# A change to a kernel

A Trainium2 kernel in raw Bass. Each change is traced through the code before it is run; then its result is given, and at the end why.

## The inputs

From the reference program:

~~~python
D_MODEL = 1024
BATCH = 1
SEQ = 512
DEPTH = 1
DEC_BATCH = 1
DEC_SEQ = 512
PAST_LEN = 128
MEM_LEN = 256
MLA_HEADS = 8
QK_NOPE_DIM = 64
QK_ROPE_DIM = 32
V_HEAD_DIM = 64
Q_LORA_RANK = 384
KV_LORA_RANK = 256
MLA_WIDTH = MLA_HEADS * V_HEAD_DIM
FNET_GROUPS = 4
FNET_GROUP_DIM = 128
FNET_WIDTH = FNET_GROUPS * FNET_GROUP_DIM
MIX_WIDTH = MLA_WIDTH + FNET_WIDTH
IN_WIDTH = Q_LORA_RANK + KV_LORA_RANK + QK_ROPE_DIM + FNET_WIDTH
XATTN_HEADS = 4
XATTN_HEAD_DIM = D_MODEL // XATTN_HEADS
D_FF = -(-8 * D_MODEL // (3 * 256)) * 256
ROPE_BASE = 10000.0
Q_BLOCK = 128
NORM_EPS = 1e-6
kernel_name = "hymba_mla_fnet_memory_encoder"
_drawn_inputs = setup_inputs
def setup_inputs(seed: int = 0) -> dict:
    key = jax.random.key(seed)
    ks = jax.random.split(key, 24)
    f32 = jnp.float32
    def w(k, shape, fan_in):
        return jax.random.normal(k, shape, f32) * (fan_in ** -0.5)
    def gain(k, shape):
        return 1.0 + 0.01 * jax.random.normal(k, shape, f32)
    L = DEPTH
    return {
        "x_prompt": jax.random.normal(ks[0], (BATCH, SEQ, D_MODEL), f32),
        "x_sample": jax.random.normal(ks[1], (DEC_BATCH, DEC_SEQ, D_MODEL), f32),
        "mem_prompt": jax.random.normal(ks[2], (BATCH, MEM_LEN, D_MODEL), f32),
        "mem_sample": jax.random.normal(ks[3], (DEC_BATCH, MEM_LEN, D_MODEL), f32),
        "ln_mix_g": gain(ks[4], (L, D_MODEL)),
        "w_in": w(ks[5], (L, D_MODEL, IN_WIDTH), D_MODEL),
        "q_norm_g": gain(ks[6], (L, Q_LORA_RANK)),
        "w_uq": w(ks[7], (L, Q_LORA_RANK, MLA_HEADS * (QK_NOPE_DIM + QK_ROPE_DIM)), Q_LORA_RANK),
        "kv_norm_g": gain(ks[8], (L, KV_LORA_RANK)),
        "w_ukv": w(ks[9], (L, KV_LORA_RANK, MLA_HEADS * (QK_NOPE_DIM + V_HEAD_DIM)), KV_LORA_RANK),
        "w_fnet": w(ks[10], (L, FNET_GROUPS, FNET_GROUP_DIM, FNET_GROUP_DIM), FNET_GROUP_DIM),
        "w_out": w(ks[11], (L, MIX_WIDTH, D_MODEL), MIX_WIDTH),
        "ln_x_g": gain(ks[12], (L, D_MODEL)),
        "mem_norm_g": gain(ks[13], (L, D_MODEL)),
        "w_xq": w(ks[14], (L, D_MODEL, D_MODEL), D_MODEL),
        "w_xkv": w(ks[15], (L, D_MODEL, 2 * D_MODEL), D_MODEL),
        "w_xo": w(ks[16], (L, D_MODEL, D_MODEL), D_MODEL),
        "ln_ffn_g": gain(ks[17], (L, D_MODEL)),
        "w_gate_up": w(ks[18], (L, D_MODEL, 2 * D_FF), D_MODEL),
        "w_down": w(ks[19], (L, D_FF, D_MODEL), D_FF),
        "final_norm_g": gain(ks[20], (D_MODEL,)),
    }
def setup_inputs(seed=0):
    import zlib
    import numpy as np
    out = dict(_drawn_inputs(seed))
    spreads = {}
    factors = {'ln_mix_g': 8.0,
     'q_norm_g': 8.0,
     'kv_norm_g': 8.0,
     'ln_x_g': 8.0,
     'mem_norm_g': 8.0,
     'ln_ffn_g': 8.0,
     'final_norm_g': 5.908}
    for name, (base, spread) in spreads.items():
        noise = np.random.default_rng([zlib.crc32(name.encode()), seed]).standard_normal(out[name].shape)
        drawn = base * np.exp(spread * noise) if base else spread * noise
        out[name] = __import__('jax').numpy.asarray(drawn.astype(out[name].dtype))
    for name, factor in factors.items():
        out[name] = (out[name] * factor).astype(out[name].dtype)
    return out
~~~

## The kernel

This version passes the check below. Parts that the changes do not touch are left out, as marked.

~~~python
from contextlib import ExitStack
import numpy as np
import concourse.bass as bass
from concourse import mybir
F32 = mybir.dt.float32
F32R = mybir.dt.float32r
ALU = mybir.AluOpType
ACT = mybir.ActivationFunctionType
AX = mybir.AxisListType
ds = bass.ds
P = 128
BANK = 512
BANKS = 8
# ... lines 14 to 16 left out
    def __init__(self, sem, per, bias=0):
        self.sem, self.per, self.bias = sem, per, bias
    def at(self, g, n):
        return self.bias + g * self.per + n
# ... lines 21 to 37 left out
def build(nc, x, mem, tables, ln_pair, w_in, q_norm_g, w_uq, kv_norm_g, w_ukv, w_fnet, w_out, ln_x_g,
          mem_norm_g, w_xq, w_xkv, w_xo, w_gate_up, w_down, final_norm_g, y):
    G, S, D = x.shape
    M = mem.shape[1]
    QR, KR = w_uq.shape[0], w_ukv.shape[0]
    FG, FD = w_fnet.shape[0], w_fnet.shape[1]
    FW = FG * FD
    ROPE = w_in.shape[1] - QR - KR - FW
    HALF = ROPE // 2
    HEADS = 8
    DQ = w_uq.shape[1] // HEADS
# ... lines 49 to 54 left out
    T = S // P
    MT = M // P
    KD = D // P
    ZW = QR + KR + ROPE
    ZP = ZW // 2
    CQ, CK = QR // P, KR // P
    QP = HEADS * DQ // 2
    PAIRS = HEADS // 2
# ... lines 63 to 65 left out
    assert (T, FG, DV, ROOT, KD) == (4, 4, 64, T, 8) and DKV == P and FD == P and CHUNKS % 2 == 1
    OUT_ROWS = [(k + PAIRS) % KD for k in range(KD)]
    tiles, pass_end = [], {}
# ... lines 69 to 82 stand in the diff
    for name, count, product in order:
        TEN[name] = tenancies
        tenancies += count
        if product:
            weight, nk, col, n = product
# ... lines 88 to 99 left out
    with ctx:
        nc_base = (nc.sbuf_base + 63) // 64 * 64
        K = 1024
        def at(name, kb, shape, dt=F32):
            return nc.alloc_sbuf_tensor_at(name, shape, dt, offset=nc_base + int(kb * K))
        def sem(name):
            return ctx.enter_context(nc.semaphore(name))
# ... lines 107 to 113 left out
        dft_hi = at("dft_hi", 70, [P, 2, 4, P], F32R)
        dft_lo = at("dft_lo", 74, [P, 2, 4, P], F32R)
        cw_hi = at("cw_hi", 78, [P, FG, 2, P], F32R)
        cw_lo = at("cw_lo", 82, [P, FG, 2, P], F32R)
        act_hi = at("act_hi", 86, [P, KD, S], F32R)
        act_lo = at("act_lo", 102, [P, KD, S], F32R)
        R = 118
        dft_raw = at("dft_raw", R + 77, [P, 2, 4, P])
        chan_raw = at("chan_raw", R + 81, [P, 2, P])
        fnet_raw = at("fnet_raw", R + 82, [P, FG, P])
# ... lines 124 to 144 stand in the diff
        k_st = at("k_st", R + 28.5, [P, T, DQ])
        q_st = at("q_st", R + 30, [P, T, DQ])
        v_st = at("v_st", R + 32, [P, 2, T, 2 * DV], F32R)
        qt_hi = at("qt_hi", R + 36, [P, 2, S], F32R)
        qt_lo = at("qt_lo", R + 40, [P, 2, S], F32R)
        kt_hi = at("kt_hi", R + 80, [P, 2, S], F32R)
        kt_lo = at("kt_lo", R + 84, [P, 2, S], F32R)
        prob = at("prob", R + 44, [P, 2, T, S])
# ... lines 153 to 160 left out
        qx_hi = at("qx_hi", R + 32, [P, KD, S], F32R)
# ... lines 162 to 165 left out
        h2_tok = at("h2_tok", R + 44, [P, 2, D])
        m_tok = at("m_tok", R + 64, [P, MT, D])
# ... lines 168 to 183 left out
        ps = ctx.enter_context(nc.psum_tensor("ps", [P, BANKS, BANK], F32))
# ... lines 185 to 188 left out
        rowmax = stats[:, 32:40]
# ... lines 190 to 196 left out
        psum_full = Count(sem("psum_full"), tenancies, 8)
        psum_free = Count(sem("psum_free"), tenancies, 1)
# ... lines 199 to 217 left out
        hi_done = Count(sem("hi_done"), 0)
# ... lines 219 to 223 left out
        fodd_hi = Count(sem("fodd_hi"), FG)
        f_ready = Count(sem("f_ready"), FG)
        c_normed = Count(sem("c_normed"), 2 * T)
        krot = Count(sem("krot"), 6)
        qrot = Count(sem("qrot"), 6 * 2)
        staged = Count(sem("staged"), 2 * HEADS)
# ... lines 230 to 262 left out
        xo_free = Count(sem("xo_free"), 2 * XH)
# ... lines 264 to 272 stand in the diff
        scale = float(DQ) ** -0.5
        xscale = float(XD) ** -0.5
        def wait_tile_used(eng, g, w):
            if w in pass_end:
                eng.wait_ge(psum_full.sem, psum_full.at(g, pass_end[w]))
# ... lines 278 to 282 left out
        def ffn_used(eng, r, m):
# ... lines 284 to 298 left out
            else:
                eng.wait_ge(psum_full.sem, psum_full.at(G, first + (16 if j == 9 else 24) + r * 48))
        def swiglu_parts(i, chunk0, ten0):
# ... lines 302 to 316 stand in the diff
        @block.sync
        def _(sp):
# ... lines 319 to 351 left out
            def load_ffn(n, slot, src, shape3):
                sp.wait_ge(w_ready.sem, w_ready.at(G, n - RING + 1))
                dst = w_raw[:, slot, :]
                if shape3:
                    dst = dst.rearrange("p (s f) -> p s f", s=2)
# ... lines 357 to 382 left out
        def _(pool):
            pool.sem_inc(w_ready.sem, w_ready.bias)
            pool.sem_inc(y_ready.sem, y_ready.bias)
            def sub(out, whole, hi):
                return nc.gpsimd.tensor_tensor(out, whole, hi.bitcast(F32), ALU.subtract)
            def weight_lo(g, w):
                n = tiles[w % NW].shape[1]
# ... lines 390 to 398 stand in the diff
            sub(dft_lo[:], dft_raw[:], dft_hi[:]).then_inc(dft_ready, 1)
            for w in range(RING):
# ... lines 401 to 408 stand in the diff
                cos, sin = rope[:, 0], rope[:, 1]
                for i, (u, v) in enumerate(((a, cos), (b, sin), (b, cos), (a, sin))):
                    nc.gpsimd.tensor_tensor(k_rot[:, i], u, v, ALU.mult).then_inc(krot.sem, 1)
# ... lines 412 to 427 left out
            def head_out(g, h, pair, j, staging):
# ... lines 429 to 433 left out
                    pool.wait_ge(vs_ready.sem, vs_ready.at(g, min(h + 2, HEADS)))
# ... lines 435 to 454 stand in the diff
                        stage(g, h + 3)
# ... lines 456 to 486 left out
        def _(act):
            def copy(out, in_):
                return nc.scalar.activation(out, in_, ACT.Copy)
# ... lines 490 to 496 left out
            def weights_hi(g, name, start=0, stop=None):
                nk = next(p[1] for m, _, p in order if m == name)
                for w in range(W[name] + start, W[name] + (nk if stop is None else stop)):
                    wait_tile_used(act, g, w)
                    weight_hi(g, w + RING)
            def square(g, n, src, junk, col, width):
                if n is not None:
                    act.wait_ge(squares.sem, squares.at(g, n))
                return nc.scalar.activation(junk, src, ACT.Square, scale=float(width) ** -0.5,
                                            accum_out=mean_sq[:, col:col + 1]).then_inc(squares.sem, 1)
            def root(g, n, start, cols):
                act.wait_ge(squares.sem, squares.at(g, n))
                nc.scalar.activation(std[:, start:start + cols], mean_sq[:, start:start + cols], ACT.Sqrt,
                                     bias=eps[:, 0:1]).then_inc(stds.sem, 1)
            def hi_out(g, ten, out, in_):
                act.wait_ge(psum_full.sem, psum_full.at(g, ten + 1))
                copy(out, in_).then_inc(hi_done.sem, 1)
            def bank(ten, n=BANK):
                return ps[:, ten % BANKS, 0:n]
            def tile4(ten):
                return bank(ten).rearrange("p (a b) -> p a b", b=P)
            def transposed_hi(g, name, t, dst, i=None):
                for j in range(2):
                    ten = TEN[name] + (2 * t if i is None else 0) + j
                    hi_out(g, ten, dst[:, 4 * j:4 * j + 4, (t if i is None else i) * P:((t if i is None else i) + 1) * P],
                           tile4(ten))
            def head_qk(g, h, slot):
                for j, dst in enumerate((qt_hi, kt_hi)):
                    act.wait_ge(qk_full.sem, qk_full.at(g, 2 * h + j + 1))
                    copy(dst[0:DQ, slot, :], ps[0:DQ, QK_BANK[j], :]).then_inc(qk_hi.sem, 1)
            def head_value(g, h, slot):
                act.wait_ge(t_full.sem, t_full.at(g, 5 * h - 5))
                copy(v_st[:, slot, :, 0:DV], kv_tok[:, :, ds(h * DKV + NOPE, DV)]).then_inc(vs_hi.sem, 1)
            def head_exp(g, h, slot, tiles=range(T)):
# ... lines 531 to 537 stand in the diff
                act.wait_ge(t_full.sem, t_full.at(g, 5 * h + b + 1))
                copy(pt_hi[:, b, :], ps[:, TV_BANK + (5 * slot + b) % 2, :]).then_inc(pt_hi_done.sem, 1)
            def head_low(g, h, slot):
                act.wait_ge(t_full.sem, t_full.at(g, 5 * h + 5))
                copy(y_low[0:DV, :], ps[DV:2 * DV, TV_BANK + (5 * slot + 4) % 2, :]).then_inc(y_low_done.sem, 1)
# ... lines 543 to 572 left out
            copy(dft_hi[:], dft_raw[:]).then_inc(const_mid, 1)
            for t in range(T):
                act.dma_start(x_res[:, T + t, :], x[1, t * P:(t + 1) * P, :]).then_inc(x1_in, 16)
            with act.Fori(0, G) as g:
                for f in range(KD):
# ... lines 578 to 613 stand in the diff
                with act.Fori(0, LOOPED) as i:
# ... lines 615 to 622 left out
                for t in range(MT):
# ... lines 624 to 632 stand in the diff
                    square(g, None, x_res[:, g * T + t, :], junk2[:, t, :], t, D)
                root(g, 3 * T + MT, 0, T)
                for i, name in enumerate(("xk0", "xk1", "xv0", "xv1")):
                    weights_hi(g, name)
                    for f in range(4 if i < 2 else MT):
                        ten = TEN[name] + f
                        if i < 2:
# ... lines 640 to 651 stand in the diff
# ... lines 652 to 656 left out
                def x_prob_t(h):
                    for b in range(MT):
                        act.wait_ge(xt_full.sem, xt_full.at(g, MT * h + b + 1))
                        copy(xpt_hi[:, h % 2, b, :], ps[:, XT_BANK[b], :]).then_inc(xt_hi.sem, 1)
                def x_out(h):
# ... lines 662 to 668 stand in the diff
# ... lines 669 to 734 left out
        def _(dve):
# ... lines 736 to 739 left out
            def sub(out, whole, hi):
                return nc.vector.tensor_tensor(out, whole, hi.bitcast(F32), ALU.subtract)
            def bank(ten, n=BANK):
                return ps[:, ten % BANKS, 0:n]
# ... lines 744 to 755 left out
            def transposed_lo(g, name, t, dst_hi, dst_lo):
                for j in range(2):
                    ten = TEN[name] + j
                    o = (slice(None), slice(4 * j, 4 * j + 4), slice(t * P, (t + 1) * P))
                    lo_out(g, HI[name] + j, ten, dst_lo[o], tile4(ten), dst_hi[o])
# ... lines 761 to 768 left out
            def head_qk(g, h, slot):
                for j, (hi, lo) in enumerate(((qt_hi, qt_lo), (kt_hi, kt_lo))):
                    dve.wait_ge(qk_hi.sem, qk_hi.at(g, 2 * h + j + 1))
                    sub(lo[0:DQ, slot, :], ps[0:DQ, QK_BANK[j], :], hi[0:DQ, slot, :]).then_inc(qk_free.sem, 1)
            def head_max(g, h, slot, half):
# ... lines 774 to 780 stand in the diff
# ... lines 781 to 812 left out
            def rotate_queries(g, i):
                q = q_tok[:, :, i * QP:(i + 1) * QP].rearrange("p t (h d) -> p t h d", d=DQ)
                a, b = q[:, :, :, NOPE:NOPE + HALF], q[:, :, :, NOPE + HALF:DQ]
                cos, sin = (rope[:, j].unsqueeze(2).broadcast_to([P, T, HEADS // 2, HALF]) for j in range(2))
                dve.wait_ge(psum_free.sem, psum_free.at(g, TEN[f"q{i}"] + T))
                for j, (u, v) in enumerate(((a, cos), (b, sin), (b, cos), (a, sin))):
                    nc.vector.tensor_tensor(q_rot[:, j], u, v, ALU.mult).then_inc(qrot.sem, 1)
                dve.wait_ge(qrot.sem, qrot.at(g, 6 * i + 4))
                nc.vector.tensor_tensor(a, q_rot[:, 0], q_rot[:, 1], ALU.subtract).then_inc(qrot.sem, 1)
                nc.vector.tensor_tensor(b, q_rot[:, 2], q_rot[:, 3], ALU.add).then_inc(qrot.sem, 1)
                dve.wait_ge(qrot.sem, qrot.at(g, 6 * i + 6))
# ... lines 824 to 846 left out
            with dve.Fori(0, G) as g:
                def norm_x(g, t, dst, gain, ten_used):
                    if ten_used is not None:
                        dve.wait_ge(psum_full.sem, psum_full.at(g, ten_used))
                    normed(dst, x_res[:, g * T + t, :], t, gain).then_inc(h_ready.sem, 1)
                for f in range(KD):
                    ten = TEN["norm1"] + f
                    lo_out(g, HI["norm1"] + f, ten, act_lo[:, f, :], bank(ten), act_hi[:, f, :])
                for c in range(FG):
# ... lines 856 to 870 stand in the diff
                    if c >= 2:
                        dve.wait_ge(f_ready.sem, f_ready.at(g, c - 1))
                    cs, fo = tile4(ten + 1), f_odd[:, c % 2]
                    nc.vector.tensor_copy(o1[:], cs[:, 2:4, :]).then_inc(o1_copied.sem, 1)
                    dve.wait_ge(o1_copied.sem, o1_copied.at(g, c + 1))
                    nc.vector.tensor_tensor(fo[:, 0, :], cs[:, 0, :], o1[:, 1, :], ALU.subtract)
                    nc.vector.tensor_tensor(fo[:, 1, :], cs[:, 1, :], o1[:, 0, :], ALU.add)
                    nc.vector.tensor_tensor(fo[:, 2, :], cs[:, 0, :], o1[:, 1, :], ALU.add)
# ... lines 879 to 916 stand in the diff
# ... lines 917 to 930 left out
                        lo_out(g, HI["mem"] + 2 * t + j, ten, mt_lo[o], tile4(ten), mt_hi[o])
# ... lines 932 to 935 left out
                for i, name in enumerate(("xk0", "xk1", "xv0", "xv1")):
# ... lines 937 to 939 left out
                    for f in range(4 if i < 2 else MT):
                        ten = TEN[name] + f
                        if i < 2:
                            lo_out(g, HI[name] + f, ten, kx_lo[:, 4 * i + f, :], bank(ten, M), kx_hi[:, 4 * i + f, :])
# ... lines 944 to 954 stand in the diff
                        dve.wait_ge(xs_full.sem, xs_full.at(g, 2 * h + p + 1))
                        nc.vector.tensor_reduce(rowmax[:, (h % 2) * T + 2 * p:(h % 2) * T + 2 * p + 2],
                                                ps[:, XS_BANK[h % 2 * 2 + p], :].rearrange("p (a b) -> p a b", b=M),
                                                AX.X, ALU.max).then_inc(xmaxed.sem, 1)
                    dve.wait_ge(xmaxed.sem, xmaxed.at(g, 2 * h + 2))
                    nc.vector.tensor_scalar(negmax[:, o], rowmax[:, o], -xscale, None, ALU.mult).then_inc(xnegated.sem, 1)
# ... lines 961 to 969 left out
                def x_prob_t(h):
                    for b in range(MT):
                        dve.wait_ge(xt_hi.sem, xt_hi.at(g, MT * h + b + 1))
                        sub(xpt_lo[:, h % 2, b, :], ps[:, XT_BANK[b], :], xpt_hi[:, h % 2, b, :]).then_inc(xt_free.sem, 1)
                def x_out(h):
                    for d in range(2):
                        dve.wait_ge(xo_hi.sem, xo_hi.at(g, 2 * h + d + 1))
                        sub(act_lo[:, 2 * h + d, :], ps[:, XO_BANK[d], :], act_hi[:, 2 * h + d, :]).then_inc(xo_free.sem, 1)
# ... lines 978 to 983 stand in the diff
# ... lines 984 to 1035 left out
        def _(pe):
# ... lines 1037 to 1039 left out
            def three(out, s_hi, s_lo, m_hi, m_lo, start, stop):
                nc.tensor.matmul(out, s_hi, m_hi, start=start, stop=False)
                nc.tensor.matmul(out, s_hi, m_lo, start=False, stop=False)
                return nc.tensor.matmul(out, s_lo, m_hi, start=False, stop=stop)
            def bank(ten, n=BANK):
                return ps[:, ten % BANKS, 0:n]
            def claim(g, ten):
                pe.wait_ge(psum_free.sem, psum_free.at(g, max(ten - BANKS + 1, 0)))
            def by_tokens(g, name, s_hi, s_lo, count, rows=None, before=None):
                nk, n = next((p[1], p[3]) for m, _, p in order if m == name)
# ... lines 1050 to 1057 stand in the diff
                            claim(g, TEN[name] + t)
                        o = slice(t * P, (t + 1) * P)
                        r = rows[k] if rows else k
                        last = three(bank(TEN[name] + t, n), s_hi[:, r, o], s_lo[:, r, o], w_hi[:, s, 0:n],
                                     w_lo[:, s, 0:n], k == 0, k == nk - 1)
                        if k == nk - 1:
# ... lines 1064 to 1074 stand in the diff
                        if k == 0:
# ... lines 1076 to 1083 left out
            def transpose_tokens(g, ten0, h_count, src):
                pe.wait_ge(h_ready.sem, h_ready.at(g, h_count))
                for j in range(2):
                    claim(g, ten0 + j)
                    for i in range(4):
                        o = slice((4 * j + i) * P, (4 * j + i + 1) * P)
                        last = nc.tensor.transpose(ps[:, (ten0 + j) % BANKS, i * P:(i + 1) * P], src[:, o], ident[:])
                    last.then_inc(psum_full.sem, 1)
# ... lines 1092 to 1105 left out
            def head_transposes(g, h):
                pe.wait_ge(staged.sem, staged.at(g, 2 * h + 2))
                for j, src in enumerate((q_st, k_st)):
                    pe.wait_ge(qk_free.sem, qk_free.at(g, 2 * h + j - 1))
                    for t in range(T):
                        last = nc.tensor.transpose(ps[0:DQ, QK_BANK[j], t * P:(t + 1) * P], src[:, t, :], ident[:])
                    last.then_inc(qk_full.sem, 1)
            def head_scores(g, h, slot, half):
                pe.wait_ge(qk_free.sem, qk_free.at(g, 2 * h + 2))
# ... lines 1115 to 1121 stand in the diff
                pe.wait_ge(prob_ready.sem, prob_ready.at(g, T * h + T))
# ... lines 1123 to 1135 left out
                last.then_inc(t_full.sem, 1)
# ... lines 1137 to 1148 stand in the diff
                            last = three(ps[:, ten % BANKS, i * 2 * P:(i + 1) * 2 * P], v_hi[:, c, o], v_lo[:, c, o],
                                         cw_hi[:, c].rearrange("p a d -> p (a d)"),
                                         cw_lo[:, c].rearrange("p a d -> p (a d)"), True, True)
                        last.then_inc(psum_full.sem, 1)
# ... lines 1153 to 1172 stand in the diff
                    for t in range(T):
# ... lines 1174 to 1187 stand in the diff
                def head_slot(g, h, slot, scores=True, qk=True):
# ... lines 1189 to 1202 left out
                    head_slot(g, h, h % 2, scores=h + 1 < HEADS, qk=h + 2 < HEADS)
# ... lines 1204 to 1224 stand in the diff
                    for p in range(2):
# ... lines 1226 to 1241 left out
                def x_out(h):
                    pe.wait_ge(xt_free.sem, xt_free.at(g, MT * h + MT))
                    for d in range(2):
                        if h >= 1:
                            pe.wait_ge(xo_free.sem, xo_free.at(g, 2 * (h - 1) + d + 1))
                        o = slice(h * XD + d * P, h * XD + (d + 1) * P)
                        for b in range(MT):
# ... lines 1249 to 1256 stand in the diff
                        x_scores(h + 2)
                    x_out(h)
                pe.wait_ge(xexps.sem, xexps.at(g, T * XH))
# ... lines 1260 to 1266 stand in the diff
                    m = GU * b + k
                    s = m % RING
                    pe.wait_ge(w_ready.sem, w_ready.at(G, m + 1))
                    pe.wait_ge(psum_free.sem, psum_free.at(G, NORM3[b] + k + 1))
# ... lines 1271 to 1329 left out
def kernel(**inputs):
# ... lines 1331 to 1336 left out
    G, S, D = arrays["x"].shape
# ... lines 1338 to 1351 left out
~~~

## The check

Each version is built for the chip and then run in the instruction-level simulator with its race detector on. The run must end, and the outputs must be finite and agree with the reference within bounds. A version can fail by a data race, a semaphore race, a deadlock, NaN or inf, wrong values, a read of memory that it has not written, or a refusal by the build. The simulator fills memory that was never written with NaN and refuses most reads of bytes that still belong to an earlier tile. The race detector takes semaphore waits and drains, with what follows from them, as order. Queue order serves between TensorE's matmuls and transposes, except in the row-tile case below; on another engine it does not order a compute instruction's write after an earlier compute instruction's read, whatever the distance. It also counts as data races, when nothing orders them, two engines on one PSUM bank and 32-partition quadrant, reads included; two matmuls from different row tiles of one tiling mode into one bank and quadrant; and two Pool instructions in which different Q7 cores both read or both write the same 16 partitions, the cores being counted from each operand's start partition. A wait on an engine's compute instruction covers its earlier compute instructions. Most reads of SBUF or PSUM bytes last written under another tensor's name are refused, padding included.

## Change 1, to the kernel above

~~~diff
--- before.py
+++ after.py
@@ -69,14 +69,16 @@
     W = {}
     TEN = {}
     order = [("norm1", 2 * T, None), ("u", 4, (w_in, KD, ZW, BANK)),
-             ("z0", T, (w_in, KD, 0, ZP)), ("z1", T, (w_in, KD, ZP, ZP)),
-             ("fourier", 12, None), ("c", CQ + CK, None),
-             ("q0", T, (w_uq, CQ, 0, QP)), ("q1", T, (w_uq, CQ, QP, QP)),
+             ("chan01", 4, None), ("z0", T, (w_in, KD, 0, ZP)),
+             ("chan23", 4, None), ("z1", T, (w_in, KD, ZP, ZP)),
+             ("positions", FG, None), ("c", CQ + CK, None),
+             ("q0", T, (w_uq, CQ, 0, QP)),
              ("kv0", T, (w_ukv, CK, 0, BANK)), ("kv1", T, (w_ukv, CK, BANK, BANK)),
+             ("q1", T, (w_uq, CQ, QP, QP)),
              ("out0", T, (w_out, KD, 0, BANK)), ("mem", 2 * MT, None), ("out1", T, (w_out, KD, BANK, BANK)),
              ("xk0", 4, (w_xkv, KD, 0, BANK)), ("n2t0", 2, None), ("xk1", 4, (w_xkv, KD, BANK, BANK)),
-             ("n2t1", 2, None), ("xv0", MT, (w_xkv, KD, D, BANK)), ("n2t2", 2, None),
-             ("xv1", MT, (w_xkv, KD, D + BANK, BANK)), ("n2t3", 2, None),
+             ("n2t1", 2, None), ("xv0", MT, (w_xkv, KD, D, BANK)), ("n2t2", 2, None), ("n2t3", 2, None),
+             ("xv1", MT, (w_xkv, KD, D + BANK, BANK)),
              ("xq0", 4, (w_xq, KD, 0, BANK)), ("xq1", 4, (w_xq, KD, BANK, BANK)),
              ("xo0", T, (w_xo, KD, 0, BANK)), ("xo1", T, (w_xo, KD, BANK, BANK))]
     tenancies = 0
@@ -124,21 +126,21 @@
         junk1 = at("junk1", R + 0, [P, T, D])
         gain_n = at("gain_n", R + 32, [P, D])
         h_tok = at("h_tok", R + 40, [P, T, D])
-        c_junk = at("c_junk", R + 64, [P, QR])
+        c_junk = at("c_junk", R + 70, [P, QR])
         u_t = at("u_t", R + 0, [P, FG, S])
         v_f = at("v_f", R + 8, [P, FG, S])
         v_hi = at("v_hi", R + 16, [P, FG, S], F32R)
         v_lo = at("v_lo", R + 24, [P, FG, S], F32R)
-        f_hi = at("f_hi", R + 32, [P, 2, 4, 2, P], F32R)
-        f_lo = at("f_lo", R + 40, [P, 2, 4, 2, P], F32R)
-        f_odd = at("f_odd", R + 52, [P, 2, 4, P])
-        o1 = at("o1", R + 48, [P, 2, P])
-        u_odd = at("u_odd", R + 49, [P, S // 2])
+        f_hi = at("f_hi", R + 32, [P, FG, 4, 2, P], F32R)
+        f_lo = at("f_lo", R + 48, [P, FG, 4, 2, P], F32R)
+        f_odd = at("f_odd", R + 64, [P, 2, 4, P])
+        o1 = at("o1", R + 68, [P, 2, P])
+        u_odd = at("u_odd", R + 69, [P, S // 2])
         z = at("z", R + 76, [P, T, ZW])
         c_gain = at("c_gain", R + 86.5, [P, QR + KR])
         c_hi = at("c_hi", R + 30, [P, CQ + CK, S], F32R)
         c_lo = at("c_lo", R + 40, [P, CQ + CK, S], F32R)
-        k_rot = at("k_rot", R + 51, [P, 4, T, HALF])
+        k_rot = at("k_rot", R + 72, [P, 4, T, HALF])
         q_rot = at("q_rot", R + 56, [P, 4, T, HEADS // 2, HALF])
         q_tok = at("q_tok", R + 0, [P, T, HEADS * DQ])
         kv_tok = at("kv_tok", R + 12, [P, T, HEADS * DKV])
@@ -264,9 +266,9 @@
         out_sent = sem("out_sent")
         HI = {}
         n = 0
-        for name, count in (("norm1", 2 * T), ("fourier", 2 * FG), ("c", CQ + CK), ("mem", 2 * MT), ("xk0", 4),
-                            ("n2t0", 2), ("xk1", 4), ("n2t1", 2), ("xv0", MT), ("n2t2", 2), ("xv1", MT),
-                            ("n2t3", 2), ("xq0", 4), ("xq1", 4)):
+        for name, count in (("norm1", 2 * T), ("chan01", 2), ("chan23", 2), ("positions", FG), ("c", CQ + CK),
+                            ("mem", 2 * MT), ("xk0", 4), ("n2t0", 2), ("xk1", 4), ("n2t1", 2), ("xv0", MT),
+                            ("n2t2", 2), ("n2t3", 2), ("xv1", MT), ("xq0", 4), ("xq1", 4)):
             HI[name] = n
             n += count
         hi_done.per = n
@@ -302,15 +304,15 @@
             if chunk0:
                 return FIRST[i // 2] + 2 * (i % 2), i % 2, i // 2
             return ten0 + 2 * i, i // G, i % G
-        FA = [0, 2, 5, 8]
-        FB = [4, 7, 10, 11]
+        FA = [TEN["chan01"], TEN["chan01"] + 2, TEN["chan23"], TEN["chan23"] + 2]
+        FB = [TEN["positions"] + c for c in range(FG)]
         XS_BANK = [(TEN["xo0"] + i) % BANKS for i in range(4)]
         XT_BANK = [(TEN["xo0"] + i) % BANKS for i in (4, 5)]
         XO_BANK = [(TEN["xo0"] + i) % BANKS for i in (6, 7)]
         QK_BANK = (0, 7)
-        TV_BANK = 1
-        S_BANK = 3
-        assert TEN["out0"] % BANKS == 5
+        S_BANK = (5, 6, 1, 2)
+        TV_BANK = 3
+        assert TEN["out0"] % BANKS == TEN["kv1"] % BANKS == TEN["xq0"] % BANKS == TEN["xo0"] % BANKS == 5
         LOOPED = (HEADS - 4) // 2
         K1 = [0, 2, 1, 3]
         block = ctx.enter_context(nc.Block())
@@ -390,9 +392,9 @@
                 s = w % RING
                 pool.wait_ge(w_hi_done.sem, w_hi_done.at(g, w + 1))
                 sub(w_lo[:, s, 0:n], w_raw[:, s, 0:n], w_hi[:, s, 0:n]).then_inc(w_ready.sem, 1)
-            def weights_lo(g, name):
+            def weights_lo(g, name, start=0, stop=None):
                 nk = next(p[1] for m, _, p in order if m == name)
-                for w in range(W[name], W[name] + nk):
+                for w in range(W[name] + start, W[name] + (nk if stop is None else stop)):
                     weight_lo(g, w + RING)
             pool.wait_ge(eps_set, 1)
             pool.wait_ge(const_mid, 1)
@@ -401,8 +403,8 @@
                 weight_lo(0, w)
             def odd_lo(g, c):
                 pool.wait_ge(fodd_hi.sem, fodd_hi.at(g, c + 1))
-                sub(f_lo[:, c % 2, 2:4].rearrange("p k r c -> p (k r) c"), f_odd[:, c % 2],
-                    f_hi[:, c % 2, 2:4].rearrange("p k r c -> p (k r) c")).then_inc(f_ready.sem, 1)
+                sub(f_lo[:, c, 2:4].rearrange("p k r c -> p (k r) c"), f_odd[:, c % 2],
+                    f_hi[:, c, 2:4].rearrange("p k r c -> p (k r) c")).then_inc(f_ready.sem, 1)
             def rotate_key(g):
                 pool.wait_ge(psum_free.sem, psum_free.at(g, TEN["z1"] + T))
                 a, b = z[:, :, QR + KR:QR + KR + HALF], z[:, :, QR + KR + HALF:ZW]
@@ -435,20 +437,26 @@
                 sub(act_lo[o, pair, :], y_sum[o, :], act_hi[o, pair, :]).then_inc(y_ready.sem, 1)
                 pool.wait_ge(y_ready.sem, y_ready.at(g, h + 1))
             with pool.Fori(0, G) as g:
-                for name in ("u", "z0", "z1"):
-                    weights_lo(g, name)
-                for c in range(FG):
-                    odd_lo(g, c)
+                weights_lo(g, "u")
+                for i in range(2):
+                    weights_lo(g, f"z{i}", 0, 4)
+                    odd_lo(g, 2 * i)
+                    weights_lo(g, f"z{i}", 4, 6)
+                    odd_lo(g, 2 * i + 1)
+                    weights_lo(g, f"z{i}", 6, 8)
                 rotate_key(g)
-                for name in ("q0", "q1", "kv0", "kv1"):
-                    weights_lo(g, name)
-                pool.wait_ge(psum_free.sem, psum_free.at(g, TEN["kv1"] + T))
+                weights_lo(g, "q0")
+                weights_lo(g, "kv0")
+                pool.wait_ge(psum_free.sem, psum_free.at(g, TEN["kv0"] + T))
                 stage(g, 0)
+                weights_lo(g, "kv1")
                 value_lo(g, 0, 0)
+                weights_lo(g, "q1")
                 stage(g, 1)
                 stage(g, 2)
                 stage(g, 3)
                 value_lo(g, 1, 1)
+                pool.wait_ge(qrot.sem, qrot.at(g, 12))
                 with pool.Fori(0, LOOPED) as i:
                     for j in range(2):
                         h = i * 2 + j + 1
@@ -531,7 +539,7 @@
                 for t in tiles:
                     if t % 2 == 0:
                         act.wait_ge(negated.sem, negated.at(g, 2 * h + t // 2 + 1))
-                    nc.scalar.activation(prob[:, slot, t, :], ps[:, S_BANK + t, :], ACT.Exp,
+                    nc.scalar.activation(prob[:, slot, t, :], ps[:, S_BANK[t], :], ACT.Exp,
                                          bias=negmax[:, slot * T + t:slot * T + t + 1], scale=scale,
                                          accum_out=rowsum[:, slot * T + t:slot * T + t + 1]).then_inc(exps.sem, 1)
             def head_prob_t(g, h, slot, b):
@@ -578,36 +586,41 @@
                     hi_out(g, TEN["norm1"] + f, act_hi[:, f, :], bank(TEN["norm1"] + f))
                 weights_hi(g, "u")
                 for c in range(FG):
-                    weights_hi(g, "z0", 2 * c, 2 * c + 1)
                     act.wait_ge(v_ready_f.sem, v_ready_f.at(g, c + 1))
                     copy(v_hi[:, c, :], v_f[:, c, :]).then_inc(v_hi_done.sem, 1)
-                    weights_hi(g, "z0", 2 * c + 1, 2 * c + 2)
-                weights_hi(g, "z1")
+                    weights_hi(g, "z0", c, c + 1)
                 def fourier_in(c):
-                    ten = TEN["fourier"] + FA[c]
-                    hi_out(g, ten, f_hi[:, c % 2, 0:2].rearrange("p k r c -> p (k r c)"), bank(ten))
+                    ten = FA[c]
+                    hi_out(g, ten, f_hi[:, c, 0:2].rearrange("p k r c -> p (k r c)"), bank(ten))
                     act.wait_ge(psum_free.sem, psum_free.at(g, ten + 2))
-                    copy(f_hi[:, c % 2, 2:4].rearrange("p k r c -> p (k r) c"), f_odd[:, c % 2]).then_inc(fodd_hi.sem, 1)
+                    copy(f_hi[:, c, 2:4].rearrange("p k r c -> p (k r) c"), f_odd[:, c % 2]).then_inc(fodd_hi.sem, 1)
                 def fourier_out(c):
-                    ten = TEN["fourier"] + FB[c]
+                    ten = FB[c]
                     hi_out(g, ten, act_hi[:, 4 + c, :].rearrange("p (n k) -> p k n", k=ROOT),
                            tile4(ten))
+                for i in range(2):
+                    if i == 1:
+                        weights_hi(g, "z1", 0, 4)
+                    fourier_in(2 * i)
+                    weights_hi(g, f"z{i}", 4, 6)
+                    fourier_in(2 * i + 1)
+                    weights_hi(g, f"z{i}", 6, 8)
+                act.wait_ge(psum_free.sem, psum_free.at(g, TEN["z1"] + T))
+                for t in range(T):
+                    square(g, 2 * t, z[:, t, 0:QR], c_junk[:, 0:QR], t, QR)
+                    square(g, 2 * t + 1, z[:, t, QR:QR + KR], c_junk[:, 0:KR], T + t, KR)
+                root(g, 2 * T, 0, 2 * T)
                 for c in range(FG):
-                    fourier_in(c)
-                    square(g, 2 * c, z[:, c, 0:QR], c_junk[:, 0:QR], c, QR)
-                    square(g, 2 * c + 1, z[:, c, QR:QR + KR], c_junk[:, 0:KR], T + c, KR)
-                    if c == FG - 1:
-                        root(g, 2 * T, 0, 2 * T)
-                    if c >= 1:
-                        fourier_out(c - 1)
-                fourier_out(FG - 1)
+                    fourier_out(c)
                 for f in range(CQ + CK):
                     hi_out(g, TEN["c"] + f, c_hi[:, f, :], bank(TEN["c"] + f))
-                for name in ("q0", "q1", "kv0", "kv1"):
+                for name in ("q0", "kv0", "kv1"):
                     weights_hi(g, name)
-                act.wait_ge(psum_free.sem, psum_free.at(g, TEN["kv1"] + T))
+                act.wait_ge(psum_free.sem, psum_free.at(g, TEN["kv0"] + T))
                 head_value(g, 0, 0)
+                weights_hi(g, "q1", 0, CK)
                 head_qk(g, 0, 0)
+                weights_hi(g, "q1", CK, CQ)
                 head_qk(g, 1, 1)
                 head_exp(g, 0, 0)
                 head_slot(g, 0, 0, 0, first=True)
@@ -624,9 +637,10 @@
                     square(g, None, m_tok[:, t, :], junk2[:, t, :], t, D)
                 root(g, 2 * T + MT, 0, MT)
                 weights_hi(g, "out0", 4, KD)
+                weights_hi(g, "out1", 0, 2)
                 for t in range(MT):
                     transposed_hi(g, "mem", t, mt_hi)
-                weights_hi(g, "out1")
+                weights_hi(g, "out1", 2, KD)
                 act.wait_ge(psum_free.sem, psum_free.at(g, TEN["out1"] + T))
                 copy(stats[:, 25:26], eps)
                 for t in range(T):
@@ -640,12 +654,11 @@
                             hi_out(g, ten, kx_hi[:, 4 * i + f, :], bank(ten, M))
                         else:
                             hi_out(g, ten, vx_hi[:, f, (i - 2) * BANK:(i - 1) * BANK], bank(ten))
-                    transposed_hi(g, f"n2t{i}", i, act_hi, i)
-                for i in range(2):
-                    weights_hi(g, f"xq{i}")
-                    for f in range(4):
-                        ten = TEN[f"xq{i}"] + f
-                        hi_out(g, ten, qx_hi[:, 4 * i + f, :], bank(ten))
+                    for t in ((i,), (i,), (2, 3), ())[i]:
+                        transposed_hi(g, f"n2t{t}", t, act_hi, t)
+                weights_hi(g, "xq0")
+                for f in range(4):
+                    hi_out(g, TEN["xq0"] + f, qx_hi[:, f, :], bank(TEN["xq0"] + f))
                 def x_exp(h):
                     act.wait_ge(xnegated.sem, xnegated.at(g, h + 1))
                     for t in range(T):
@@ -662,7 +675,11 @@
                     for d in range(2):
                         act.wait_ge(xo_full.sem, xo_full.at(g, 2 * h + d + 1))
                         copy(act_hi[:, 2 * h + d, :], ps[:, XO_BANK[d], :]).then_inc(xo_hi.sem, 1)
+                weights_hi(g, "xq1", 0, 4)
                 x_exp(0)
+                weights_hi(g, "xq1", 4, KD)
+                for f in range(4):
+                    hi_out(g, TEN["xq1"] + f, qx_hi[:, 4 + f, :], bank(TEN["xq1"] + f))
                 for h in range(XH):
                     x_prob_t(h)
                     if h >= 1:
@@ -774,7 +791,7 @@
                 o = slice(slot * T + 2 * half, slot * T + 2 * half + 2)
                 for t in range(2 * half, 2 * half + 2):
                     dve.wait_ge(s_full.sem, s_full.at(g, T * h + t + 1))
-                    nc.vector.reduce_max(rowmax[:, slot * T + t:slot * T + t + 1], ps[:, S_BANK + t, :],
+                    nc.vector.reduce_max(rowmax[:, slot * T + t:slot * T + t + 1], ps[:, S_BANK[t], :],
                                          AX.X).then_inc(maxed.sem, 1)
                 dve.wait_ge(maxed.sem, maxed.at(g, T * h + 2 * half + 2))
                 nc.vector.tensor_scalar(negmax[:, o], rowmax[:, o], -scale, None, ALU.mult).then_inc(negated.sem, 1)
@@ -856,15 +873,10 @@
                     butterflies(g, c)
                 for c in range(FG):
                     butterflies_lo(g, c)
-                for i in range(2):
-                    for t in range(T):
-                        ten = TEN[f"z{i}"] + t
-                        dve.wait_ge(psum_full.sem, psum_full.at(g, ten + 1))
-                        nc.vector.tensor_copy(z[:, t, i * ZP:(i + 1) * ZP], bank(ten, ZP)).then_inc(psum_free.sem, 1)
                 def fourier_in(c):
-                    ten = TEN["fourier"] + FA[c]
-                    o = (slice(None), c % 2, slice(0, 2))
-                    dve.wait_ge(hi_done.sem, hi_done.at(g, HI["fourier"] + (0 if c == 0 else 2 * c - 1) + 1))
+                    ten = FA[c]
+                    o = (slice(None), c, slice(0, 2))
+                    dve.wait_ge(hi_done.sem, hi_done.at(g, HI["chan01"] + c + 1))
                     sub(f_lo[o].rearrange("p k r c -> p (k r c)"), bank(ten),
                         f_hi[o].rearrange("p k r c -> p (k r c)")).then_inc(psum_free.sem, 1)
                     dve.wait_ge(psum_full.sem, psum_full.at(g, ten + 2))
@@ -879,38 +891,44 @@
                     nc.vector.tensor_tensor(fo[:, 3, :], cs[:, 1, :], o1[:, 0, :],
                                             ALU.subtract).then_inc(psum_free.sem, 1)
                 def fourier_out(c):
-                    ten = TEN["fourier"] + FB[c]
-                    n = HI["fourier"] + (2 * c + 2 if c < FG - 1 else 2 * c + 1)
+                    ten = FB[c]
+                    n = HI["positions"] + c
                     lo_out(g, n, ten, act_lo[:, 4 + c, :].rearrange("p (n k) -> p k n", k=ROOT), tile4(ten),
                            act_hi[:, 4 + c, :].rearrange("p (n k) -> p k n", k=ROOT))
-                for c in range(FG):
-                    fourier_in(c)
-                    if c >= 1:
-                        fourier_out(c - 1)
+                for i in range(2):
+                    fourier_in(2 * i)
+                    fourier_in(2 * i + 1)
+                    for t in range(T):
+                        ten = TEN[f"z{i}"] + t
+                        dve.wait_ge(psum_full.sem, psum_full.at(g, ten + 1))
+                        nc.vector.tensor_copy(z[:, t, i * ZP:(i + 1) * ZP], bank(ten, ZP)).then_inc(psum_free.sem, 1)
+                fourier_out(0)
+                fourier_out(1)
                 dve.wait_ge(cgain_in, (g + 1) * 32)
                 invert(g, 0, 2 * T)
                 for t in range(T):
                     a, b = z[:, t, 0:QR], z[:, t, QR:QR + KR]
                     normed(a, a, t, c_gain[:, 0:QR]).then_inc(c_normed.sem, 1)
                     normed(b, b, T + t, c_gain[:, QR:QR + KR]).then_inc(c_normed.sem, 1)
-                fourier_out(FG - 1)
+                fourier_out(2)
+                fourier_out(3)
                 for f in range(CQ + CK):
                     lo_out(g, HI["c"] + f, TEN["c"] + f, c_lo[:, f, :], bank(TEN["c"] + f), c_hi[:, f, :])
-                for i in range(2):
+                def latents_out(name, dst, i, n):
                     for t in range(T):
-                        ten = TEN[f"q{i}"] + t
+                        ten = TEN[name] + t
                         dve.wait_ge(psum_full.sem, psum_full.at(g, ten + 1))
-                        nc.vector.tensor_copy(q_tok[:, t, i * QP:(i + 1) * QP], bank(ten, QP)).then_inc(psum_free.sem, 1)
-                    rotate_queries(g, i)
-                for i in range(2):
-                    for t in range(T):
-                        ten = TEN[f"kv{i}"] + t
-                        dve.wait_ge(psum_full.sem, psum_full.at(g, ten + 1))
-                        nc.vector.tensor_copy(kv_tok[:, t, i * BANK:(i + 1) * BANK], bank(ten)).then_inc(psum_free.sem, 1)
+                        nc.vector.tensor_copy(dst[:, t, i * n:(i + 1) * n], bank(ten, n)).then_inc(psum_free.sem, 1)
+                latents_out("q0", q_tok, 0, QP)
+                rotate_queries(g, 0)
+                latents_out("kv0", kv_tok, 0, BANK)
+                latents_out("kv1", kv_tok, 1, BANK)
                 head_qk(g, 0, 0)
+                latents_out("q1", q_tok, 1, QP)
                 head_max(g, 0, 0, 0)
                 head_max(g, 0, 0, 1)
                 head_qk(g, 1, 1)
+                rotate_queries(g, 1)
                 head_normalise(g, 0, 0)
                 head_slot(g, 0, 0, first=True)
                 with dve.Fori(0, LOOPED) as i:
@@ -944,11 +962,13 @@
                         else:
                             o = (slice(None), f, slice((i - 2) * BANK, (i - 1) * BANK))
                             lo_out(g, HI[name] + f, ten, vx_lo[o], bank(ten), vx_hi[o])
-                    transposed_lo(g, f"n2t{i}", i, act_hi, act_lo)
-                for i in range(2):
+                    for t in ((i,), (i,), (2, 3), ())[i]:
+                        transposed_lo(g, f"n2t{t}", t, act_hi, act_lo)
+                def x_queries(i):
                     for f in range(4):
                         ten = TEN[f"xq{i}"] + f
                         lo_out(g, HI[f"xq{i}"] + f, ten, qx_lo[:, 4 * i + f, :], bank(ten), qx_hi[:, 4 * i + f, :])
+                x_queries(0)
                 def x_scores(h):
                     o = slice((h % 2) * T, (h % 2) * T + T)
                     for p in range(2):
@@ -978,6 +998,7 @@
                 x_scores(0)
                 x_scores(1)
                 x_normalise(0)
+                x_queries(1)
                 for h in range(XH):
                     x_prob_t(h)
                     if h >= 1:
@@ -1050,8 +1071,8 @@
                 for k in range(nk):
                     w = W[name] + k
                     s = w % RING
-                    if before and k == before[0]:
-                        before[1]()
+                    if before and k in before:
+                        before[k]()
                     pe.wait_ge(w_ready.sem, w_ready.at(g, w + 1))
                     for t in range(count):
                         if k == 0:
@@ -1064,11 +1085,13 @@
                             last.then_inc(psum_full.sem, 1)
                     if k < nk - 1:
                         last.then_inc(w_used.sem, 1)
-            def by_features(g, name, m_hi, m_lo, n, split=None):
+            def by_features(g, name, m_hi, m_lo, n, split=None, before=None):
                 for k in range(KD):
                     w = W[name] + k
                     s = w % RING
                     pe.wait_ge(w_ready.sem, w_ready.at(g, w + 1))
+                    if before and k in before:
+                        before[k]()
                     if split is not None:
                         pe.wait_ge(psum_free.sem, psum_free.at(g, split + k + 1))
                     for f in range(4):
@@ -1115,7 +1138,7 @@
                 for t in range(2 * half, 2 * half + 2):
                     pe.wait_ge(exps.sem, exps.at(g, T * (h - 1) + t + 1))
                     o = slice(t * P, (t + 1) * P)
-                    three(ps[:, S_BANK + t, :], qt_hi[0:DQ, slot, o], qt_lo[0:DQ, slot, o],
+                    three(ps[:, S_BANK[t], :], qt_hi[0:DQ, slot, o], qt_lo[0:DQ, slot, o],
                           kt_hi[0:DQ, slot, :], kt_lo[0:DQ, slot, :],
                           True, True).then_inc(s_full.sem, 1)
             def head_probs(g, h, slot, half):
@@ -1137,12 +1160,10 @@
             with pe.Fori(0, G) as g:
                 transpose_features(g, TEN["norm1"], 0, h_tok)
                 by_features(g, "u", act_hi, act_lo, S, split=TEN["norm1"])
-                by_tokens(g, "z0", act_hi, act_lo, T)
-                by_tokens(g, "z1", act_hi, act_lo, T)
                 def fourier_channels(c):
                     pe.wait_ge(v_ready.sem, v_ready.at(g, c + 1))
                     for b in range(2):
-                        ten = TEN["fourier"] + FA[c] + b
+                        ten = FA[c] + b
                         claim(g, ten)
                         for i in range(2):
                             o = slice((2 * b + i) * P, (2 * b + i + 1) * P)
@@ -1153,20 +1174,21 @@
                 def fourier_positions(c):
                     pe.wait_ge(dft_ready, 1)
                     pe.wait_ge(f_ready.sem, f_ready.at(g, c + 1))
-                    ten = TEN["fourier"] + FB[c]
+                    ten = FB[c]
                     claim(g, ten)
-                    pe.wait_ge(psum_free.sem, psum_free.at(g, TEN["fourier"] + FA[c] + 1))
+                    pe.wait_ge(psum_free.sem, psum_free.at(g, FA[c] + 1))
                     for k in range(ROOT):
                         for a in range(2):
-                            last = three(ps[:, ten % BANKS, K1[k] * P:(K1[k] + 1) * P], f_hi[:, c % 2, k, a, :],
-                                         f_lo[:, c % 2, k, a, :], dft_hi[:, a, k, :], dft_lo[:, a, k, :],
+                            last = three(ps[:, ten % BANKS, K1[k] * P:(K1[k] + 1) * P], f_hi[:, c, k, a, :],
+                                         f_lo[:, c, k, a, :], dft_hi[:, a, k, :], dft_lo[:, a, k, :],
                                          a == 0, a == 1)
                     last.then_inc(psum_full.sem, 1)
+                by_tokens(g, "z0", act_hi, act_lo, T, before={3: lambda: fourier_channels(0),
+                                                              5: lambda: fourier_channels(1)})
+                by_tokens(g, "z1", act_hi, act_lo, T, before={3: lambda: fourier_channels(2),
+                                                              5: lambda: fourier_channels(3)})
                 for c in range(FG):
-                    fourier_channels(c)
-                    if c >= 1:
-                        fourier_positions(c - 1)
-                fourier_positions(FG - 1)
+                    fourier_positions(c)
                 pe.wait_ge(c_normed.sem, c_normed.at(g, 2 * T))
                 for f in range(CQ + CK):
                     claim(g, TEN["c"] + f)
@@ -1174,14 +1196,18 @@
                         last = nc.tensor.transpose(ps[:, (TEN["c"] + f) % BANKS, t * P:(t + 1) * P],
                                                    z[:, t, f * P:(f + 1) * P], ident[:])
                     last.then_inc(psum_full.sem, 1)
-                pe.wait_ge(psum_free.sem, psum_free.at(g, TEN["c"] + CQ + CK))
-                for i in range(2):
-                    by_tokens(g, f"q{i}", c_hi, c_lo, T)
-                for i in range(2):
-                    by_tokens(g, f"kv{i}", c_hi[:, CQ:CQ + CK, :], c_lo[:, CQ:CQ + CK, :], T)
-                pe.wait_ge(psum_free.sem, psum_free.at(g, TEN["kv1"] + T))
-                head_transposes(g, 0)
+                def split(f):
+                    return lambda: pe.wait_ge(psum_free.sem, psum_free.at(g, TEN["c"] + f + 1))
+                def head_0():
+                    pe.wait_ge(psum_free.sem, psum_free.at(g, TEN["kv1"] + T))
+                    head_transposes(g, 0)
+                by_tokens(g, "q0", c_hi, c_lo, T, before={f: split(f) for f in range(CQ)})
+                by_tokens(g, "kv0", c_hi[:, CQ:CQ + CK, :], c_lo[:, CQ:CQ + CK, :], T,
+                          before={f: split(CQ + f) for f in range(CK)})
+                by_tokens(g, "kv1", c_hi[:, CQ:CQ + CK, :], c_lo[:, CQ:CQ + CK, :], T)
+                by_tokens(g, "q1", c_hi, c_lo, T, before={CQ - 1: head_0})
                 head_scores(g, 0, 0, 0)
+                pe.wait_ge(psum_free.sem, psum_free.at(g, TEN["q1"] + T))
                 head_scores(g, 0, 0, 1)
                 head_transposes(g, 1)
                 head_scores(g, 1, 1, 0)
@@ -1204,21 +1230,21 @@
                 def heads_done():
                     pe.wait_ge(t_free.sem, t_free.at(g, 5 * HEADS))
                     pe.wait_ge(y_ready.sem, y_ready.at(g, HEADS))
-                by_tokens(g, "out0", act_hi, act_lo, T, OUT_ROWS, before=(PAIRS, heads_done))
-                for t in range(MT):
-                    transpose_tokens(g, TEN["mem"] + 2 * t, t + 1, m_tok[:, t, :])
-                by_tokens(g, "out1", act_hi, act_lo, T, OUT_ROWS)
+                by_tokens(g, "out0", act_hi, act_lo, T, OUT_ROWS, before={PAIRS: heads_done})
+                def memory():
+                    for t in range(MT):
+                        transpose_tokens(g, TEN["mem"] + 2 * t, t + 1, m_tok[:, t, :])
+                by_tokens(g, "out1", act_hi, act_lo, T, OUT_ROWS, before={2: memory})
                 pe.wait_ge(psum_free.sem, psum_free.at(g, TEN["mem"] + 2 * MT))
                 for i, name in enumerate(("xk0", "xk1", "xv0", "xv1")):
                     if i < 2:
                         by_features(g, name, mt_hi, mt_lo, M)
                     else:
                         by_tokens(g, name, mt_hi, mt_lo, MT)
-                    transpose_tokens(g, TEN[f"n2t{i}"], MT + i + 1, h2_tok[:, i % 2, :])
+                    for t in ((i,), (i,), (2, 3), ())[i]:
+                        transpose_tokens(g, TEN[f"n2t{t}"], MT + t + 1, h2_tok[:, t % 2, :])
                 pe.wait_ge(psum_free.sem, psum_free.at(g, TEN["n2t3"] + 2))
-                for i in range(2):
-                    by_features(g, f"xq{i}", act_hi, act_lo, S)
-                pe.wait_ge(psum_free.sem, psum_free.at(g, TEN["xq1"] + 4))
+                by_features(g, "xq0", act_hi, act_lo, S)
                 def x_scores(h):
                     if h >= 2:
                         pe.wait_ge(xexps.sem, xexps.at(g, T * (h - 1)))
@@ -1249,8 +1275,12 @@
                             last = three(ps[:, XO_BANK[d], :], vx_hi[:, b, o], vx_lo[:, b, o], xpt_hi[:, h % 2, b, :],
                                          xpt_lo[:, h % 2, b, :], b == 0, b == MT - 1)
                         last.then_inc(xo_full.sem, 1)
-                x_scores(0)
-                x_scores(1)
+                def first_scores():
+                    pe.wait_ge(psum_free.sem, psum_free.at(g, TEN["xq0"] + 4))
+                    x_scores(0)
+                    x_scores(1)
+                by_features(g, "xq1", act_hi, act_lo, S, before={4: first_scores})
+                pe.wait_ge(psum_free.sem, psum_free.at(g, TEN["xq1"] + 4))
                 for h in range(XH):
                     x_prob_t(h)
                     if h + 2 < XH:
@@ -1260,7 +1290,7 @@
                 pe.wait_ge(xo_free.sem, xo_free.at(g, 2 * (XH - 1)))
                 def heads_out():
                     pe.wait_ge(xo_free.sem, xo_free.at(g, 2 * XH))
-                by_tokens(g, "xo0", act_hi, act_lo, T, before=(KD - 2, heads_out))
+                by_tokens(g, "xo0", act_hi, act_lo, T, before={KD - 2: heads_out})
                 by_tokens(g, "xo1", act_hi, act_lo, T)
             def first_chunk(b):
                 for k in range(GU):
~~~

### Trace

1. Hunks in order.
- `order`: renumbers the tenancies. "fourier" splits into chan01, chan23 and positions, q1 moves behind kv1, and xv1 moves behind n2t3.
- Memory map: f_hi grows in place; c_junk, f_lo, f_odd, o1, u_odd and k_rot move.
- `HI`: new hi_done bases. FA and FB hold absolute tenancies. S_BANK becomes a tuple, TV_BANK 3.
- Pool: `weights_lo` takes a range, f_lo is indexed by c, and the main order changes, with `stage(g, 0)` after kv0.
- ACT: S_BANK[t], a new Fourier order, `head_value` after kv0's wait, out1 and xq1 weights split.
- DVE: S_BANK[t], Fourier and z interleaved, `latents_out`, q1 late, `x_queries`.
- PE: `before` becomes a dict, channels go inside z0 and z1, head 0 inside q1, memory inside out1, first scores inside xq1.

2. Tenancies: norm1 0-7, u 8-11, chan01 12-15, z0 16-19, chan23 20-23, z1 24-27, positions 28-31, c 32-36, q0 37-40, kv0 41-44, kv1 45-48, q1 49-52, out0 53-56, mem 57-60, out1 61-64, xk0 65-68, n2t0 69-70, xk1 71-74, n2t1 75-76, xv0 77-78, n2t2 79-80, n2t3 81-82, xv1 83-84, xq0 85-88, xq1 89-92, xo0 93. Modulo 8, 53, 45, 85 and 93 all give 5, so the assert holds.

3. Do channels inside z0 break the psum_full order? z0 claims 16-19 at k=0 but signals at k=7. Channel 0 signals 12 and 13 at k=3, channel 1 signals 14 and 15 at k=5, then z0 signals 16-19. DVE frees in the same order: `fourier_in(0)`, `fourier_in(1)`, the z0 copies, then channels 2 and 3 and z1. The claim of 24 asks for 17 frees, and tenancy 16 is the seventeenth. Counts and banks agree.

4. Can the weight ring stall there? ACT copies v_hi 0 before it waits for z0 tile 0, and v_hi 3 after tile 2 is used. PE needs v_ready 1 only before tile 3. ACT then takes z0 tile 3, `fourier_in(0)`, tiles 4-5, `fourier_in(1)`, tiles 6-7. Pool follows the same sequence with `odd_lo`. DVE `fourier_in(2)` waits for f_ready 1, which comes from `odd_lo(0)`. No cycle appears in the printed lines.

5. Fourier buffers, in KiB from R: f_hi 32-48, f_lo 48-64, f_odd 64-68, o1 68-69, u_odd 69-70, c_junk 70-71.5, k_rot 72-73, z 76-86.5. These are disjoint. h_tok (40-56) is overwritten only after psum_full passes 12, hence after PE's norm1 transposes. c_hi (30-40) and c_lo (40-50) overwrite f_hi and f_lo only after the c transposes, which PE issues after all positions. The Trainium skill's tensor-engine page states that MATMULs start and complete in program order, so that reuse is ordered.

6. Next, the buffers around the moved q1. c_hi is `[P, CQ + CK, S]`, 5 x 512 x 4 bytes = 10 KiB at R+30: feature 0 at 30-32, feature 1 at 32-34, feature 2 at 34-36, features 3-4 at 36-40. q1 reads features 0, 1, 2 at k = 0, 1, 2. Head buffers: q_st at R+30, 4 x 96 x 4 = 1.5 KiB, 30-31.5; v_st at R+32, 2 slots of 4 x 128 x 4 = 2 KiB, so slot 0 is 32-34; qt_hi slot 0 is 36-38; qt_lo slot 0 is 40-42; prob slot 0 is 44-52.

7. Are qt and prob safe? `head_qk(g, 0, 0)` waits for qk_full from `head_0`, issued before k=2, thus after q1's k=0 and k=1. qt_hi covers features 3-4, last read by kv1. qt_lo slot 0 covers c_lo feature 0, already read. prob covers c_lo features 2-4, and its write follows s_full, issued after all of q1. q_rot at 56-60 overlaps prob slot 1, whose write waits on DVE's head 1 maxima, queued after `rotate_queries(g, 1)` and reached through negated. All of these are covered.

8. Is v_st slot 0 safe against q1's k=1? ACT runs `weights_hi` for q0, kv0, kv1, then `act.wait_ge(psum_free.sem, psum_free.at(g, TEN["kv0"] + T))`, then `head_value(g, 0, 0)`. Its body is printed: it waits for `t_full.at(g, 5 * h - 5)`, at h=0 a value five below this trip's base, then writes `v_st[:, slot, :, 0:DV]`, the first half of each 512-byte row in 32-34. The strongest wait before it is the last kv1 tile, psum_full 49. PE signals 49 at the end of kv1 and only then starts q1: 12 matmuls at k=0, then k=1, which reads c_hi[:, 1, :] at 32-34.

9. Does something later hold ACT or PE? `weights_hi(g, "q1", 0, CK)`, which waits for q1 tiles 0 and 1, stands after `head_value`. On the PE side k=1 has only w_ready and no wait for vs_hi; either way a wait there would put the write before the read. The removed line was the wait for kv1's frees, when q1 preceded kv0 and kv1 in the order. With q1 last, no kv count covers it. ACT's write and PE's read of c_hi feature 1 are unordered in every trip.

10. The same on Pool: `stage(g, 0)` follows frees up to kv0, 45. The claim of q1's tenancy 52 also asks for 45 frees, so q1's k=0 read of c_hi[:, 0, :] at 30-32 cannot have finished on that evidence. The body of `stage` is left out, but its q_st at 30-31.5 must be ready before `head_0` transposes it. The printed Pool order has no wait for q1 before it. This is a second suspect, resting partly on unseen lines.

11. The remaining places. In the cross part, `first_scores` waits for xq0's four frees (89), and xq1's claims at k=0 take banks 1-4. The scores use banks 5-8 modulo 8, that is 5, 6, 7, 0, which held xq0. memory() inside out1 signals 57-60 before out1's 61-64. n2t3 before xv1 keeps the tenancy order on PE, ACT and DVE alike. S_BANK (5, 6, 1, 2) against q1's banks 1-4: scores 0 and 1 use 5 and 6, while 2 and 3 wait for q1's frees. These are consistent.

12. Forecast: the pair in step 8 has no ordering path under any schedule, so an unordered access to SBUF is the expected report. If the write lands first, the same read also finds bytes under another name; that depends on timing, whereas the missing order does not. A data race ranks first.

Verdict before the run: it fails with a data race (chance of passing: 5 in 100).

### Result

The version failed with a data race.

~~~text
RaceCondition: Single-core race (core 0)
READ(c_hi_80) without proper synchronization with prior op WRITE(q_st_87) which is Pool instruction #53, but this READ is only synchronized with Pool instructions through #48.
Prior Instruction I-1098 :  PL TensorCopy out=[dt.float32@q_st_87_set:[[384, 128], [1, 384]]] in=[dt.float32@q_tok_84_set:[[3072, 128], [768, 4], [1, 96]]]  update:S[staged]++1
Current Instruction I-5996 :  PE Matmult wait:S[psum_free]>=R[PE_tmp_5993] out=[dt.float32@ps_set+512:[[4096, 128], [1, 384]]] in=[dt.float32r@w_hi_50_set+512:[[3072, 128], [1, 384]], dt.float32r@c_hi_80_set:[[2560, 128], [1, 128]]] start_tensor_calc=True stop_tensor_calc=False tile_size=(128, 128) tile_position=(0, 0) 
~~~

## Trying a fix

Step 10 found it: Pool #53 writes q_st_87 with no wait for q1's k=0 matmul reading c_hi_80; its Pool order reaches only #48. Step 8's v_st pair is the same slip. `stage(g, 0)` must follow q1 tile 0, `head_value(g, 0, 0)` tile 1.

~~~diff
--- before.py
+++ after.py
@@ -449,4 +449,5 @@
                 weights_lo(g, "kv0")
                 pool.wait_ge(psum_free.sem, psum_free.at(g, TEN["kv0"] + T))
+                wait_tile_used(pool, g, W["q1"])
                 stage(g, 0)
                 weights_lo(g, "kv1")
@@ -618,6 +619,6 @@
                     weights_hi(g, name)
                 act.wait_ge(psum_free.sem, psum_free.at(g, TEN["kv0"] + T))
+                weights_hi(g, "q1", 0, CK)
                 head_value(g, 0, 0)
-                weights_hi(g, "q1", 0, CK)
                 head_qk(g, 0, 0)
                 weights_hi(g, "q1", CK, CQ)
~~~

Pool now writes q_st only after q1's k=0 reads, and ACT writes v_st slot 0 only after k=1; `value_lo` follows through vs_hi. Neither wait closes a cycle: q1 first needs `stage(g, 0)` in `head_0`, before k=2, and its weight tiles are prepared earlier. Slot 1 likely follows `weights_hi(g, "q1", CK, CQ)`. The risk is the left-out branch of `wait_tile_used` and a fault further on, in the cross part or the left-out buffers, that this one hid. Chance of passing: 72 in 100.

The patched version passed the check.

The pass confirms that both waits order the copies into `q_st` and `v_st` slot 0 after q1's reads, without deadlock. It was not run on a chip. The patch cures the fault and gives up the overlap of `stage(g, 0)` with the kv1 pass and q1's k=0 and of `head_value(g, 0, 0)` with k=0 and k=1. "must follow" holds only while the buffers share bytes. The `wait_tile_used` branch is left out, and neither hunk was tested alone.

## Why change 1 failed

The rule is the check's: only waits, drains and what follows from them order two engines. In the passing kernel q1 preceded both kv passes, and Pool and ACT waited for `TEN["kv1"] + T`, which covered every `c_hi` read before the head buffers were written. A chip would be exposed too: the Trainium skill's architecture page calls unsynchronised access to one memory a real hazard, and q1 could multiply staged queries.

The trace in hindsight. The forecast was right. Steps 6 and 8-10 decided it. Step 10 names the reported pair, calling it "a second suspect"; the result confirms it. Step 8's pair, `v_st` slot 0 against feature 1, was not reported; the printed lines show it unordered, but no run tested it alone. The patched version orders both pairs and leaves the buffers where they were. Step 8's limit of psum_full 49 leans on the left-out filling of `pass_end`, step 7's prob slot 1 on the left-out `head_slot`, and step 10 on the left-out body of `stage`.

To carry over. When a pass is moved later in an order, list every buffer it reads and every later tensor laid over those bytes, and check that each overwriting write is ordered, directly or through other waits, after the moved pass's reads of those bytes; a wait for the pass that used to be last no longer gives that order.
